# A change to a kernel

A Trainium2 kernel in raw Bass. Each change is traced through the code before it is run; then its result is given, and at the end why.

## The inputs

From the reference program:

~~~python
D_MODEL = 1024
BATCH = 1
SEQ = 512
DEPTH = 2
CHUNK = 64
Q_BLOCK = 128
A_WIDTH = D_MODEL // 2
A_HEADS = 4
A_DK = A_WIDTH // A_HEADS
A_DV = A_WIDTH // A_HEADS
B_WIDTH = D_MODEL - A_WIDTH
B_HEADS = 4
B_HEAD_DIM = B_WIDTH // (2 * B_HEADS)
EVEN_IN = 4 * A_WIDTH + 3 * B_WIDTH
C_HEADS = 16
C_HEAD_DIM = D_MODEL // C_HEADS
ODD_IN = 4 * D_MODEL + C_HEADS
D_FF = -(-8 * D_MODEL // (3 * 256)) * 256
N_EVEN = (DEPTH + 1) // 2
N_ODD = DEPTH // 2
ALPHA = (2 * DEPTH) ** 0.25
BETA = (8 * DEPTH) ** -0.25
MASK_VALUE = -1e30
kernel_name = "hybrid_hgrn2_diffattn_fox_deepnorm"
F32 = jnp.float32
_drawn_inputs = setup_inputs
def setup_inputs(seed: int = 0) -> dict:
    key = jax.random.key(seed)
    ks = jax.random.split(key, 21)
    nrm = lambda k, shape, s: jax.random.normal(k, shape, F32) * s
    d_in = D_MODEL ** -0.5
    return {
        "x": nrm(ks[0], (BATCH, SEQ, D_MODEL), 1.0),
        "even_w_in": nrm(ks[1], (N_EVEN, D_MODEL, EVEN_IN), d_in),
        "even_w_out": nrm(ks[2], (N_EVEN, D_MODEL, D_MODEL), d_in * BETA),
        "hgrn_lb_logits": nrm(ks[3], (N_EVEN, A_WIDTH), 0.1),
        "diff_lq1": nrm(ks[4], (N_EVEN, B_HEAD_DIM), 0.1),
        "diff_lk1": nrm(ks[5], (N_EVEN, B_HEAD_DIM), 0.1),
        "diff_lq2": nrm(ks[6], (N_EVEN, B_HEAD_DIM), 0.1),
        "diff_lk2": nrm(ks[7], (N_EVEN, B_HEAD_DIM), 0.1),
        "hgrn_norm_g": 1.0 + nrm(ks[8], (N_EVEN, A_DV), 0.02),
        "diff_norm_g": 1.0 + nrm(ks[9], (N_EVEN, 2 * B_HEAD_DIM), 0.02),
        "fox_w_in": nrm(ks[10], (N_ODD, D_MODEL, ODD_IN), d_in),
        "fox_w_out": nrm(ks[11], (N_ODD, D_MODEL, D_MODEL), d_in * BETA),
        "fox_b_f": 2.0 + nrm(ks[12], (N_ODD, C_HEADS), 0.1),
        "fox_qnorm_g": 1.0 + nrm(ks[13], (N_ODD, C_HEAD_DIM), 0.02),
        "fox_knorm_g": 1.0 + nrm(ks[14], (N_ODD, C_HEAD_DIM), 0.02),
        "ffn_w1": nrm(ks[15], (DEPTH, D_MODEL, 2 * D_FF), d_in),
        "ffn_w2": nrm(ks[16], (DEPTH, D_FF, D_MODEL), D_FF ** -0.5 * BETA),
        "ln1_g": 1.0 + nrm(ks[17], (DEPTH, D_MODEL), 0.02),
        "ln1_b": nrm(ks[18], (DEPTH, D_MODEL), 0.02),
        "ln2_g": 1.0 + nrm(ks[19], (DEPTH, D_MODEL), 0.02),
        "ln2_b": nrm(ks[20], (DEPTH, D_MODEL), 0.02),
    }
def setup_inputs(seed=0):
    import zlib
    import numpy as np
    out = dict(_drawn_inputs(seed))
    spreads = {}
    factors = {'diff_lq1': 3.054,
     'diff_lk1': 8.0,
     'diff_lq2': 8.0,
     'diff_lk2': 3.491,
     'hgrn_norm_g': 8.0,
     'diff_norm_g': 8.0,
     'fox_b_f': 64.0,
     'fox_qnorm_g': 8.0,
     'fox_knorm_g': 8.0}
    for name, (base, spread) in spreads.items():
        noise = np.random.default_rng([zlib.crc32(name.encode()), seed]).standard_normal(out[name].shape)
        drawn = base * np.exp(spread * noise) if base else spread * noise
        out[name] = __import__('jax').numpy.asarray(drawn.astype(out[name].dtype))
    for name, factor in factors.items():
        out[name] = (out[name] * factor).astype(out[name].dtype)
    return out
~~~

## The kernel

This version passes the check below. Parts that the changes do not touch are left out, as marked.

~~~python
import math
from contextlib import ExitStack
import concourse.bass as bass
from concourse import mybir
F32 = mybir.dt.float32
F32R = mybir.dt.float32r
BF16 = mybir.dt.bfloat16
U16 = mybir.dt.uint16
ALU = mybir.AluOpType
ACT = mybir.ActivationFunctionType
AX_X = mybir.AxisListType.X
P = 128
D = 1024
TS = 512
NT = TS // P
KD = D // P
DEPTH = 2
AH = 4
FH = 16
HD = 64
CHUNK = 64
HA = HD + 2
D_FF = 2816
NF = D_FF // P
ALPHA = (2 * DEPTH) ** 0.25
LAM_INIT = 0.8 - 0.6 * math.exp(-0.3 * 0)
LEVELS = [64, 32, 16, 8, 4, 2, 1]
SLOT = 2048
RAW = 2
RING = 3
PIECES = 4
FOX_ORDER = [("q", 0), ("k", 0), ("v", 0), ("q", 1), ("k", 1), ("v", 1), ("q", 2), ("k", 2),
             ("q", 3), ("k", 3), ("g", 0), ("g", 1)]
FOX_FIRST = 3
QUARTER = 4 * NT
TINY = 2.0 ** -64
LN_EXP = "natural_log_exp_and_others"
def weight_chunks(w):
    out = []
    def feature_major(stage, m, n0):
        out.append((stage, [(0, m[:, n0:n0 + 256].rearrange("(k p) n -> p k n", p=P), KD, 256)], KD * 256))
    def token_major(stage, m, n0, k0, nk, width=512):
        src = m[k0 * P:(k0 + nk) * P, n0:n0 + width].rearrange("(k p) n -> p k n", p=P)
        out.append((stage, [(0, src, nk, width)], nk * width))
    def columns(stage, m, n0):
        token_major(stage, m, n0, 0, 4)
        token_major(stage, m, n0, 4, 4)
    def tail(l, mixer_out):
        for half in range(2):
            columns(f"out{l}", mixer_out, half * 512)
        for j in range(NF):
            w1 = w["ffn_w1"][l].rearrange("(k p) n -> p k n", p=P)
            out.append((f"up{l}", [(0, w1[:, :, j * P:(j + 1) * P], KD, P),
                                   (KD * P, w1[:, :, D_FF + j * P:D_FF + (j + 1) * P], KD, P)], SLOT))
        for half in range(2):
            k0 = 0
            for nk in [2, 4, 4, 4, 4, 4]:
                token_major(f"down{l}", w["ffn_w2"][l], half * 512, k0, nk)
                k0 += nk
    we = w["even_w_in"][0]
    for stage, n0 in (("a_f", 512), ("a_q", 0)):
# ... lines 62 to 64 left out
    for stage, n0 in (("b_q", 2048), ("b_k", 2560)):
# ... lines 66 to 80 left out
def build(nc, w, out):
    chunks = weight_chunks(w)
    stage_chunks = {}
    for c, (stage, _, _) in enumerate(chunks):
        stage_chunks.setdefault(stage, []).append(c)
    with ExitStack() as ctx:
        top = [-(-nc.sbuf_base // 32) * 32]
        def at(name, shape, dt, offset):
            return nc.alloc_sbuf_tensor_at(name, shape, dt, offset=offset)
        def place(name, free, dt, size):
            t = at(name, [P, *free], dt, top[0])
            n = size
            for f in free:
                n *= f
            top[0] += -(-n // 32) * 32
            return t
        x_res = place("x_res", [NT, D], F32, 4)
        xT_hi = place("xT_hi", [KD, TS], F32R, 4)
        xT_lo = place("xT_lo", [KD, TS], F32R, 4)
# ... lines 100 to 102 left out
        ident = place("ident", [P], F32, 4)
# ... lines 104 to 110 left out
        gains = place("gains", [12], F32, 4)
        arena = top[0]
        def take(name, free, dt, at_el):
            t = at(name, [P, *free], dt, arena + 4 * at_el)
            n = 1
            for f in free:
                n *= f
            return t, at_el + n
# ... lines 119 to 141 left out
        v_all, e = take("v_all", [NT, D], F32, e)
        o_fox, e = take("o_fox", [NT, D], F32, e)
        p_fox, e = take("p_fox", [3, TS], F32, e)
        pT_fox, e = take("pT_fox", [2, TS], F32, e)
        qn, e = take("qn", [2, 4, HA], F32, e)
        sq, e = take("sq", [2, 256], F32, e)
        tri, e = take("tri", [P], F32, e)
        ones, e = take("ones", [P], F32, e)
        gate, e = take("gate", [5, NT, FH], F32, e)
        fox_ms, e = take("fox_ms", [2, 3, 4], F32, e)
        bf_row, e = take("bf_row", [FH], F32, e)
        assert e <= 2 * NF * TS, e
        top[0] = arena + 2 * NF * TS * 4
        assert top[0] <= nc.sbuf_top, (top[0], nc.sbuf_top)
        banks = ctx.enter_context(nc.psum_tensor("banks", [P, 8, 512], F32))
        psum = [banks[:, b, :] for b in range(8)]
        def sem(name):
            return ctx.enter_context(nc.semaphore(name))
        w_loaded = [sem(f"w_loaded{i}") for i in range(RAW)]
        hi_ready, lo_ready, w_used = sem("hi_ready"), sem("lo_ready"), sem("w_used")
        consts_in, fox_in, x_in, out_done = sem("consts_in"), sem("fox_in"), sem("x_in"), sem("out_done")
        lam_in = sem("lam_in")
        bank_full = [sem(f"bank{b}_full") for b in range(8)]
        freed = {"act": [sem(f"bank{b}_read_act") for b in range(8)],
                 "dve": [sem(f"bank{b}_read_dve") for b in range(8)]}
        act_step, dve_step = sem("act_step"), sem("dve_step")
        T_hi, T_lo = sem("T_hi"), sem("T_lo")
        S = {}
        def named(*names):
            for n in names:
                S[n] = sem(n)
# ... lines 173 to 180 left out
        PAIR = {(t, t): t for t in range(NT)} | {(0, 1): 4, (1, 2): 5, (2, 3): 6, (0, 2): 7, (1, 3): 8, (0, 3): 9}
        uses, bank_count, last = {}, [0] * 8, [None] * 8
# ... lines 183 to 185 left out
        masks_f32 = bkT[:, :, :].rearrange("p h n -> p (h n)")[:, 0:n_masks * P].rearrange("p (m n) -> p m n", n=P)
        consts = [(ident[:, :], w["c_ident"]), (masks_f32, w["c_masks"]),
                  (gains[:, 0:1], w["hgrn_norm_g"].rearrange("o d -> d o")),
                  (gains[:, 1:2], w["diff_norm_g"].rearrange("o d -> d o")),
                  (gains[0:HD, 4:5], w["fox_qnorm_g"].rearrange("o d -> d o")),
                  (gains[0:HD, 5:6], w["fox_knorm_g"].rearrange("o d -> d o")),
                  (gains[HD:P, 4:6], w["c_ones"][0:P - HD, 0:2]),
                  ]
        consts += [(gains[:, 8 + h:9 + h], w["hgrn_lb_logits"][:, h * P:(h + 1) * P].rearrange("o d -> d o"))
                   for h in range(AH)]
        consts += [(ln_rows[i:i + 1, :], row) for i, row in enumerate(rows)]
        lam_loads = [(bv[:, 0, i * HD:(i + 1) * HD], w[n][0:1, :].to_broadcast([P, HD]))
                     for i, n in enumerate(("diff_lq1", "diff_lk1", "diff_lq2", "diff_lk2"))]
        fox_loads = [(tri[:, :], w["c_tri"]), (ones[:, :], w["c_ones"]),
                     (bf_row[:, :], w["fox_b_f"][0:1, :].to_broadcast([P, FH]))]
        N_CONSTS, N_FOX = len(consts), len(fox_loads)
        block = ctx.enter_context(nc.Block())
        def chunk_at(stage, i=0):
            return stage_chunks[stage][i]
        def hi(c, a, n):
            return w_hi[c % RING][:, a:a + n]
        def lo(c, a, n):
            return w_lo[c % RING][:, a:a + n]
        units = []
# ... lines 210 to 230 left out
        D_UNITS = AH * NT
        gate_pieces = [(c, p) for c in stage_chunks["a_g"] for p in range(PIECES)]
        GATE_AT = len(gate_pieces) + 1
# ... lines 234 to 236 left out
        F_UNITS = 4 * QUARTER
# ... lines 238 to 245 left out
        def heads_at(i):
            if not 0 <= i < len(fox_slots) or fox_slots[i][0] is None:
                return None
            c, p = fox_slots[i][0]
            stage = chunks[c][0]
            if stage[3] not in "qk":
                return None
            part, j = "qk".index(stage[3]), int(stage[4])
            return part, j, p, (2 * j + part) * NT + p
        def group_at(i):
            if not 0 <= i < len(fox_slots) or fox_slots[i][0] is None:
                return None
            c, p = fox_slots[i][0]
            stage = chunks[c][0]
            return (stage, p) if stage[3] in "vg" and stage_chunks[stage][1] == c else None
        def nth(kinds, u):
            return sum(1 for k, _, _ in units[:u] if k in kinds)
        MM = ("diag", "level", "kdec", "kdec2")
        ARG = ("level", "kdec")
        EXP = ("level", "qdec", "kdec")
        DEC = ("level", "qdec", "kdec", "kdec2")
        def groups_of(c):
            stage = chunks[c][0]
            i = stage_chunks[stage].index(c)
            if stage in ("a_f", "a_q", "b_q", "b_k"):
                return [(stage, 2 * i), (stage, 2 * i + 1)]
            if stage == "fox_f" or i % 2 == 1:
                return [(stage, t) for t in range(NT)]
            return []
        def dec_buf(n):
            return o_even[:, 2 + n % 2, 512:D]
        def exp_buf(n):
            return o_even[:, n % 2, 512:D]
        def halves(ap, b):
            return ap.rearrange("p (n two b) -> p n two b", two=2, b=b)
        def fox_gate(half, t):
            return v_all[:, t, 0:512] if half == 0 else qA[:, 0, t, :]
        def silu_buf(j):
            return silu_g[:, j, :]
        def h_buf(j):
            return psum[4 + j % 2]
        @block.tensor
        def _(pe):
            mm = nc.tensor.matmul
            def open_bank(key, bank, reader):
                if last[bank]:
                    who, count = last[bank]
                    pe.wait_ge(freed[who][bank], count)
                read_count[reader][bank] += 1
                bank_count[bank] += 1
                last[bank] = (reader, read_count[reader][bank])
                uses[key] = (bank, bank_count[bank], reader)
                return psum[bank]
            def close_bank(key, ins):
                ins.then_inc(bank_full[uses[key][0]], 1)
            def used_with_bank(c, key):
                chunk_used[c] = (bank_full[uses[key][0]], uses[key][1])
            alone = [0]
            def used_alone(c, ins):
                ins.then_inc(w_used, 1)
                alone[0] += 1
                chunk_used[c] = (w_used, alone[0])
            gid = [0]
            def next_gemm_bank():
                gid[0] += 1
                return (gid[0] - 1) % 4
            def products(acc, l_hi, l_lo, r_hi, r_lo, first, final):
                mm(acc, l_hi, r_lo, start=first, stop=False)
                mm(acc, l_lo, r_hi, start=False, stop=False)
                return mm(acc, l_hi, r_hi, start=False, stop=final)
            def weights_in(c):
                pe.wait_ge(hi_ready, c + 1)
                pe.wait_ge(lo_ready, c + 1)
            def feature_chunk(c, reader):
                stage, _, _ = chunks[c]
                weights_in(c)
                for j, key in enumerate(groups_of(c)):
# ... lines 323 to 332 left out
                    yield
            def token_chunk(c, reader, src_hi, src_lo, k_base, first, final, width=512):
                stage, _, size = chunks[c]
                nk = size // width
                weights_in(c)
                for t in range(NT):
                    key = (stage, t) if not isinstance(final, tuple) else (*final, t)
                    if first:
                        open_bank((stage, "acc", t, c), next_gemm_bank(), reader)
                        acc_bank[t] = uses[(stage, "acc", t, c)]
                    acc = psum[acc_bank[t][0]][:, 0:width]
                    for k in range(nk):
                        tok = slice(t * P, (t + 1) * P)
                        ins = products(acc, src_hi[:, k_base + k, tok], src_lo[:, k_base + k, tok],
                                       hi(c, k * width, width), lo(c, k * width, width),
                                       first and k == 0, bool(final) and k == nk - 1)
                    if final:
                        uses[key] = acc_bank[t]
                        close_bank(key, ins)
                    if t == NT - 1:
                        if final:
                            used_with_bank(c, key)
                        else:
                            used_alone(c, ins)
                    yield
            acc_bank = [None] * NT
            def columns(stage, reader, src_hi=xT_hi, src_lo=xT_lo):
                a, b = stage_chunks[stage]
                yield from token_chunk(a, reader, src_hi, src_lo, 0, True, False)
                yield from token_chunk(b, reader, src_hi, src_lo, 4, False, True)
            def drain(pieces):
                for _ in pieces:
                    pass
            turns = [0]
            def turn_tile(tag, t, src, ready):
                for r in range(2):
                    if r == 0:
                        ready()
                    key = (tag, t, r)
                    acc = open_bank(key, t, "dve")
                    for j in range(4):
                        f = (4 * r + j) * P
                        ins = nc.tensor.transpose(acc[:, j * P:(j + 1) * P], src[:, t, f:f + P], ident[:, :])
                    close_bank(key, ins)
            def wait_tiles(n):
                pe.wait_ge(T_hi, 2 * n)
                pe.wait_ge(T_lo, 2 * n)
            pe.wait_ge(consts_in, 16 * N_CONSTS)
            for t in range(NT):
                turn_tile("x", t, x_res, lambda: pe.wait_ge(x_in, 16))
            turned_tiles = [NT]
            def norm_tail(tag, step, src_tiles):
                for t in range(NT + 2):
                    if t < NT:
                        src_tiles(t)
                    if t >= 2:
                        n = step * NT + t - 1
                        turn_tile(tag, t - 2, x_res, lambda: pe.wait_ge(S["norm_done"], n))
                turned_tiles[0] += NT
            def mixer_out(l):
                o = o_even if l == 0 else o_fox
                for t in range(NT):
                    turn_tile(f"o{l}", t, o, lambda: pe.wait_ge(S["o_ready"], l * NT + t + 1))
                turned_tiles[0] += NT
                wait_tiles(turned_tiles[0])
                a, b, c2, d2 = stage_chunks[f"out{l}"]
                drain(token_chunk(a, "dve", xT_hi, xT_lo, 0, True, False))
                drain(token_chunk(b, "dve", xT_hi, xT_lo, 4, False, (f"out{l}", 0)))
                tail_products((f"out{l}", 1), [(c2, 0), (d2, 4)], xT_hi, xT_lo, f"n1_{l}", 2 * l)
# ... lines 402 to 429 left out
            def swiglu(l):
                wait_tiles(turned_tiles[0])
                for j, c in enumerate(stage_chunks[f"up{l}"]):
                    weights_in(c)
                    for part in range(2):
                        key = (f"up{l}", j, part)
                        acc = open_bank(key, next_gemm_bank(), "act" if part == 0 else "dve")
                        for k in range(KD):
                            a = part * KD * P + k * P
                            ins = products(acc[:, :], hi(c, a, P), lo(c, a, P), xT_hi[:, k, :],
                                           xT_lo[:, k, :], k == 0, k == KD - 1)
                        close_bank(key, ins)
                    used_with_bank(c, key)
                cs = stage_chunks[f"down{l}"]
                pe.wait_ge(S["h_lo"], (l + 1) * NF)
                spread_rows(2 * l + 1)
                k0 = 0
                for i in range(6):
                    drain(token_chunk(cs[i], "dve", hT_hi, hT_lo, k0, i == 0, (f"down{l}", 0) if i == 5 else False))
                    k0 += chunks[cs[i]][2] // 512
                k0 = 0
                for i in range(6, 9):
                    drain(token_chunk(cs[i], "dve", hT_hi, hT_lo, k0, i == 6, False))
                    k0 += chunks[cs[i]][2] // 512
                parts = []
                for i in range(9, 12):
                    parts.append((cs[i], k0))
                    k0 += chunks[cs[i]][2] // 512
                tail_products((f"down{l}", 1), parts, hT_hi, hT_lo, f"n2_{l}", 2 * l + 1, acc_open=True)
            def spread_rows(n):
                for i in range(4):
                    key = ("rows", n, i)
                    acc = open_bank(key, 4 + i, "dve")
                    row = 2 * n + i // 2
                    sel = ident[0:8, row:row + 1].to_broadcast([8, P])
                    close_bank(key, mm(acc[:, :], sel, ln_rows[0:8, (i % 2) * 512:(i % 2) * 512 + 512],
                                       start=True, stop=True))
# ... lines 467 to 469 left out
            def unit_products(u):
# ... lines 471 to 490 left out
                if kind == "kdec2":
                    pe.wait_ge(S["dec_done"], nth(DEC, u) + 1)
                    for i, t in enumerate((2, 3, 3)):
                        ins = mm(acc[:, i * P:(i + 1) * P], k_dec2[:, i, :], q_dec[:, t * P:(t + 1) * P],
# ... lines 495 to 497 left out
                if kind == "value":
                    acc = open_bank(("value", h), 6 + h % 2, "dve")
                    pe.wait_ge(S["merge_done"], 10 * (h + 1))
                    pe.wait_ge(S["i_done"], NT)
                    for t in range(NT):
                        for s in range(t + 1):
# ... lines 504 to 519 left out
            for stage in ("a_i", "b_q", "b_k", "b_v"):
                drain(pieces[stage])
            pe.wait_ge(S["bq_done"], 4)
            pe.wait_ge(S["bk_done"], 4)
            pe.wait_ge(S["bv_done"], 4)
            N = D_UNITS
            gen = columns("a_g", "act")
            for s in range(N + 3):
# ... lines 528 to 541 left out
                if 2 <= s < N + 2:
                    u = s - 2
                    i = u % NT
                    pe.wait_ge(S["mix_done"], u + 1)
                    acc = open_bank(("pT", u), 2 if wide and u % 2 else 6, "act")
                    for j in range(i + 1):
# ... lines 548 to 550 left out
                if s >= 3:
                    u = s - 3
                    h, i = u // NT, u % NT
                    pe.wait_ge(S["pT_done"], u + 1)
                    acc = open_bank(("diff", u), 3 if wide and u % 2 else 7, "dve")
                    for j in range(i + 1):
                        ins = mm(acc[:, 0:P], pT_diff[:, u % 2, j * P:(j + 1) * P], bv[:, j, h * P:(h + 1) * P],
                                 start=j == 0, stop=j == i)
                    close_bank(("diff", u), ins)
            spread_rows(0)
            mixer_out(0)
            swiglu(0)
            wait_tiles(turned_tiles[0])
            drain(token_chunk(stage_chunks["fox_f"][0], "dve", xT_hi, xT_lo, 0, True, True, FH))
            pe.wait_ge(fox_in, 16 * N_FOX)
            def turn_heads(part, j, t, n):
                pe.wait_ge(S["qn_done"], n + 1)
                key = ("heads", n)
                acc = open_bank(key, 7, "act")
                for i in range(4):
                    ins = nc.tensor.transpose(acc[0:HA, i * P:(i + 1) * P], qn[:, n % 2, i, :], ident[:, :])
                close_bank(key, ins)
            def gates():
                acc = open_bank("cum", 6, "dve")
                pe.wait_ge(S["logf_done"], 1)
                for t in range(NT):
                    for s in range(t + 1):
                        ins = mm(acc[:, t * FH:(t + 1) * FH], (tri if s == t else ones)[:, :], gate[:, 2, s, :],
                                 start=s == 0, stop=s == t)
                close_bank("cum", ins)
            running = {}
            for i, (piece, s) in enumerate(fox_slots):
                if piece:
                    stage = chunks[piece[0]][0]
                    if stage not in running:
# ... lines 586 to 596 left out
                if s < F_UNITS:
# ... lines 598 to 600 left out
                    if s % QUARTER == 0:
                        pe.wait_ge(S["qA_done"], 2 * NT * (j + 1))
                        pe.wait_ge(S["v_done"], NT * (j // 2 + 1))
                    acc = open_bank(("fs", s), 7 if s > 3 * QUARTER and s % 2 else 4, "act")
                    mm(acc[:, 0:n], qA[0:HA, j % 2, h % 4, i * P:(i + 1) * P], kA[0:HA, j % 2, h % 4, 0:n],
                       start=True, stop=False)
                    close_bank(("fs", s), mm(acc[:, n - P:n], ident_bf[:, :], fox_mask[:, :], start=False, stop=True))
                if 2 <= s < F_UNITS + 2:
                    u = s - 2
                    i = u % NT
                    pe.wait_ge(S["fexp"], u + 1)
                    acc = open_bank(("fT", u), 5, "act")
                    for j in range(i + 1):
# ... lines 614 to 616 left out
                if s >= 3:
                    u = s - 3
                    h, i = u // NT, u % NT
                    pe.wait_ge(S["fpT"], u + 1)
                    acc = open_bank(("fv", u), 6, "dve")
                    for j in range(i + 1):
# ... lines 623 to 631 left out
        def _(sp):
            sp.dma_start(x_res[:, :, :], w["x"][0].rearrange("(t p) d -> p t d", p=P)).then_inc(x_in, 16)
            def load(c):
                if c >= RAW:
                    sp.wait_ge(lo_ready, c - RAW + 1)
                for off, src, a, b in chunks[c][1]:
                    dst = w_raw[c % RAW][:, off:off + a * b].rearrange("p (a b) -> p a b", a=a)
                    sp.dma_start(dst, src).then_inc(w_loaded[c % RAW], 16)
            load(0)
            for dst, src in consts:
                sp.dma_start(dst, src).then_inc(consts_in, 16)
            for dst, src in lam_loads:
                sp.dma_start(dst, src).then_inc(lam_in, 16)
            for c in range(1, len(chunks)):
                if c == chunk_at("fox_f") + RAW:
                    sp.wait_ge(S["norm_done"], 2 * NT)
                    for dst, src in fox_loads:
                        sp.dma_start(dst, src).then_inc(fox_in, 16)
                load(c)
            o = out[0].rearrange("(t p) d -> p t d", p=P)
            for t in range(NT):
                sp.wait_ge(S["norm_done"], 3 * NT + t + 1)
                sp.dma_start(o[:, t, :], x_res[:, t, :]).then_inc(out_done, 16)
            sp.wait_ge(out_done, 16 * NT)
        @block.gpsimd
        def _(pool):
            for c, (_, _, size) in enumerate(chunks):
                pool.wait_ge(hi_ready, c + 1)
                if c >= RING:
                    pool.wait_ge(*chunk_used[c - RING])
                for a in range(0, size, 1024):
                    n = min(1024, size - a)
                    ins = nc.gpsimd.tensor_tensor(w_lo[c % RING][:, a:a + n], w_raw[c % RAW][:, a:a + n],
                                                  w_hi[c % RING][:, a:a + n].bitcast(F32), ALU.subtract)
                ins.then_inc(lo_ready, 1)
        def reader_of(eng, counts):
            def full(key):
                bank, n, _ = uses[key]
                eng.wait_ge(bank_full[bank], n)
                return psum[bank]
            def chain(ins, s):
                ins.then_inc(s, 1)
                counts[id(s)] = counts.get(id(s), 0) + 1
                eng.wait_ge(s, counts[id(s)])
            return full, chain
        @block.scalar
        def _(act):
# ... lines 679 to 686 left out
            for c, (_, loads, _) in enumerate(chunks):
                loaded[c % RAW] += 16 * len(loads)
                need.append(loaded[c % RAW])
            def hi_upto(n):
                while rounded[0] < min(n, len(chunks)):
                    c = rounded[0]
                    act.wait_ge(w_loaded[c % RAW], need[c])
                    if c >= RING:
                        act.wait_ge(*chunk_used[c - RING])
                    size = chunks[c][2]
                    chain(fn(w_hi[c % RING][:, 0:size], w_raw[c % RAW][:, 0:size], ACT.Copy), hi_ready)
                    rounded[0] += 1
            def split_hi(tag, t):
                for r in range(2):
                    acc = full((tag, t, r))
                    dst = xT_hi[:, 4 * r:4 * r + 4, t * P:(t + 1) * P]
                    src = acc[:, :].rearrange("p (k n) -> p k n", k=4)
                    if tag == "o0":
                        chain(fn(dst, src, ACT.Copy, scale=gains[:, r:r + 1]), T_hi)
                    else:
                        chain(fn(dst, src, ACT.Copy), T_hi)
            roots = [0]
            def root(dst, src, arg_sem, n, done):
                act.wait_ge(arg_sem, n)
                step(fn(dst, src, ACT.Ln))
                chain(fn(dst, dst, ACT.Exp, scale=-0.5), done)
            def evac(key, dst, src_fn, func=ACT.Copy):
                acc = full(key)
                release(fn(dst, src_fn(acc), func), key)
# ... lines 716 to 720 left out
            for t in range(NT):
                split_hi("x", t)
                hi_upto(3)
            def projected(stage, dst, func):
                for h in range(AH):
                    hi_upto(stage_chunks[stage][h // 2] + 3)
                    evac((stage, h), dst[:, h, :], whole, func)
# ... lines 728 to 784 left out
            N = D_UNITS
# ... lines 786 to 829 left out
            def mixer_tail(l):
                for t in range(NT):
                    split_hi(f"o{l}", t)
                hi_upto(stage_chunks[f"out{l}"][0] + 3)
                hi_upto(stage_chunks[f"out{l}"][2] + 2)
                hi_upto(stage_chunks[f"up{l}"][0] + 1)
                norm_act(f"n1_{l}", 2 * l, stage_chunks[f"up{l}"][0])
            def norm_act(tag, step_n, after):
                nc.scalar.preload_act_table_set(LN_EXP)
                for t in range(NT):
                    root(stats[:, t, 14:15], stats[:, t, 13:14], S["ln_arg"], AH + step_n * NT + t + 1, S["ln_done"])
                    if t >= 1:
                        if t == NT - 1:
                            hi_upto(after + 1)
                        split_hi(tag, t - 1)
                hi_upto(after + 2)
                split_hi(tag, NT - 1)
                hi_upto(after + 3)
            def swiglu_act(l):
                for j, c in enumerate(stage_chunks[f"up{l}"]):
                    hi_upto(c + 2)
                    acc = full((f"up{l}", j, 0))
                    release(fn(silu_buf(j), acc[:, :], ACT.Silu), (f"up{l}", j, 0))
                    act.sem_inc(S["silu_done"], 1)
                    hi_upto(c + 3)
                    if j >= 1:
                        act.wait_ge(S["h_mul"], l * NF + j)
                        chain(fn(hT_hi[:, j - 1, :], h_buf(j - 1), ACT.Copy), S["h_hi"])
                act.wait_ge(S["h_mul"], l * NF + NF)
                chain(fn(hT_hi[:, NF - 1, :], h_buf(NF - 1), ACT.Copy), S["h_hi"])
                cs = stage_chunks[f"down{l}"]
                hi_upto(cs[-1] + 1)
                norm_act(f"n2_{l}", 2 * l + 1, cs[-1] + 1)
            mixer_tail(0)
            swiglu_act(0)
            act.wait_ge(S["f_arg"], 1)
            chain(fn(gate[:, 1, :, :], gate[:, 1, :, :], ACT.Exp), S["f_exp"])
            act.wait_ge(S["f_arg"], 2)
            nc.scalar.preload_act_table_set("natural_log")
            chain(fn(gate[:, 1, :, :], gate[:, 1, :, :], ACT.Ln), S["f_ln"])
            nc.scalar.preload_act_table_set(LN_EXP)
            for i, (piece, s) in enumerate(fox_slots):
                if i == 0:
                    continue
                if piece and piece[1] == 1:
                    hi_upto(piece[0] + 3)
# ... lines 876 to 928 left out
        def _(dve):
# ... lines 930 to 935 left out
            split = [0]
            def split_lo(tag, t):
                for r in range(2):
                    split[0] += 1
                    acc = full((tag, t, r))
                    dve.wait_ge(T_hi, split[0])
                    tok = slice(t * P, (t + 1) * P)
                    dst = xT_lo[:, 4 * r:4 * r + 4, tok]
                    high = xT_hi[:, 4 * r:4 * r + 4, tok].bitcast(F32)
                    src = acc[:, :].rearrange("p (k n) -> p k n", k=4)
                    if tag == "o0":
                        ins = stt(dst, src, gains[:, r:r + 1], high, ALU.mult, ALU.subtract)
                    else:
                        ins = tt(dst, src, high, ALU.subtract)
                    release(ins, (tag, t, r))
                    dve.sem_inc(T_lo, 1)
            def free_now(key):
                s = freed["dve"][uses[key][0]]
                counts[id(s)] = counts.get(id(s), 0) + 1
                dve.sem_inc(s, 1)
            def refine(r, var, tmp):
                step(tt(tmp, r, r, ALU.mult))
                step(tt(tmp, tmp, var, ALU.mult))
                step(ts(tmp, tmp, -0.5, 1.5, ALU.mult, ALU.add))
                step(tt(r, r, tmp, ALU.mult))
# ... lines 961 to 1081 left out
            U = len(units)
# ... lines 1083 to 1090 left out
            N = D_UNITS
# ... lines 1092 to 1124 left out
            dve.sem_inc(S["o_ready"], NT)
            def add_left(key, t, half):
                xs = x_res[:, t, half * 512:(half + 1) * 512]
                release(stt(xs, xs, ALPHA, full(key)[:, :], ALU.mult, ALU.add), key)
                step(v.bn_stats(stats[:, t, 6 * half:6 * half + 6], xs))
            def norm(tag, name, n):
                for t in range(NT):
# ... lines 1132 to 1142 left out
                    xs = x_res[:, t, :].rearrange("p (a b) -> p a b", a=2)
                    step(stt(xs, xs, st[:, 12:13], banks[:, 4:6, :], ALU.subtract, ALU.mult))
                    chain(stt(xs, xs, r, banks[:, 6:8, :], ALU.mult, ALU.add), S["norm_done"])
                    if t == NT - 1:
                        for i in range(4):
                            free_now(("rows", n, i))
                    if t >= 1:
                        split_lo(tag, t - 1)
                split_lo(tag, NT - 1)
            def mixer_tail(l):
                for t in range(NT):
                    split_lo(f"o{l}", t)
                for t in range(NT):
                    add_left((f"out{l}", 0, t), t, 0)
                norm(f"n1_{l}", (f"out{l}",), 2 * l)
            def swiglu_dve(l):
                for j in range(NF):
                    dve.wait_ge(S["silu_done"], l * NF + j + 1)
                    if j >= 2:
                        dve.wait_ge(S["h_hi"], l * NF + j - 1)
                    acc = full((f"up{l}", j, 1))
                    release(tt(h_buf(j), silu_buf(j), acc[:, :], ALU.mult), (f"up{l}", j, 1))
                    dve.sem_inc(S["h_mul"], 1)
                    if j >= 1:
                        lo_h(l, j - 1)
                lo_h(l, NF - 1)
                for t in range(NT):
                    add_left((f"down{l}", 0, t), t, 0)
                norm(f"n2_{l}", (f"down{l}",), 2 * l + 1)
            def lo_h(l, j):
                dve.wait_ge(S["h_hi"], l * NF + j + 1)
                chain(tt(hT_lo[:, j, :], h_buf(j), hT_hi[:, j, :].bitcast(F32), ALU.subtract), S["h_lo"])
            mixer_tail(0)
            swiglu_dve(0)
            dve.wait_ge(fox_in, 16 * N_FOX)
            for t in range(NT):
                key = ("fox_f", t)
                release(tt(gate[:, 0, t, :], full(key)[:, 0:FH], bf_row[:, :], ALU.add), key)
            step(ts(gate[:, 1, :, :], gate[:, 0, :, :], -1.0, None, ALU.mult))
            chain(tt(gate[:, 1, :, :], gate[:, 1, :, :], gate[:, 0, :, :], ALU.min), S["f_arg"])
            dve.wait_ge(S["f_exp"], 1)
            chain(ts(gate[:, 1, :, :], gate[:, 1, :, :], 1.0, None, ALU.add), S["f_arg"])
            dve.wait_ge(S["f_ln"], 1)
            step(ts(gate[:, 0, :, :], gate[:, 0, :, :], 0.0, None, ALU.min))
            chain(tt(gate[:, 2, :, :], gate[:, 0, :, :], gate[:, 1, :, :], ALU.subtract), S["logf_done"])
            step(v.memset(qn[:, :, :, HD:HA], 1.0))
            def square_sums(part, j, t, n):
                dve.wait_ge(S["sq_done"], n + 1)
                m = fox_ms[:, n % 2, :, :]
                step(v.tensor_reduce(m[:, 0, :], sq[:, n % 2, :].rearrange("p (h d) -> p h d", h=4), AX_X, ALU.add))
                chain(ts(m[:, 0, :], m[:, 0, :], 1.0 / HD, 1e-6, ALU.mult, ALU.add), S["qvar"])
            def fox_heads(part, j, t, n):
# ... lines 1195 to 1198 left out
                if n >= 2:
                    full(("heads", n - 2))
                q = qn[:, n % 2, :, :]
                release(tt(q[:, :, 0:HD], full(key)[:, 0:256].rearrange("p (h d) -> p h d", h=4),
                           m[:, 1, :].unsqueeze(2).to_broadcast([P, 4, HD]), ALU.mult), key)
                if n == 0:
                    cum = full("cum")[:, 0:NT * FH].rearrange("p (t h) -> p t h", t=NT)
                    step(v.tensor_copy(gate[:, 3, :, :], cum))
                    release(ts(gate[:, 4, :, :], cum, -1.0, None, ALU.mult), "cum")
                hs = slice(4 * j, 4 * j + 4)
                step(v.tensor_copy(q[:, :, HD + part], gate[:, 3 + part, t, hs]))
                chain(v.memset(q[:, :, HD + 1 - part], 1.0), S["qn_done"])
            def gate_fox(half, t, done):
                dve.wait_ge(S["g_done"], half + 1)
                o = o_fox[:, t, half * 512:(half + 1) * 512]
                chain(tt(o, o, fox_gate(half, t), ALU.mult), done)
            for i, (piece, s) in enumerate(fox_slots):
# ... lines 1216 to 1241 left out
_INS = ["x", "even_w_in", "even_w_out", "hgrn_lb_logits", "diff_lq1", "diff_lk1", "diff_lq2", "diff_lk2",
        "hgrn_norm_g", "diff_norm_g", "fox_w_in", "fox_w_out", "fox_b_f", "fox_qnorm_g", "fox_knorm_g",
        "ffn_w1", "ffn_w2", "ln1_g", "ln1_b", "ln2_g", "ln2_b"]
def _constants():
# ... lines 1246 to 1250 left out
    for n, z in enumerate(LEVELS):
        same = i[:, None] // (2 * z) == i[None, :] // (2 * z)
        masks[:, 2 + n, :] = same & (i[:, None] % (2 * z) < z) & (i[None, :] % (2 * z) >= z)
    return {
        "c_ident": np.eye(P, dtype=np.float32),
        "c_masks": masks,
        "c_tri": (i[:, None] <= i[None, :]).astype(np.float32),
        "c_ones": np.ones((P, P), np.float32),
    }
def kernel(**inputs):
    import numpy as _np
    import concourse.bacc as _bacc
    from concourse import mybir as _mybir
    from concourse.bass_utils import run_bass_kernel_spmd as _run
    nc = _bacc.Bacc("TRN2", target_bir_lowering=False, num_devices=1)
    arrays, args = {}, {}
    for name, a in [(n, inputs[n]) for n in _INS] + list(_constants().items()):
        a = _np.ascontiguousarray(a)
        arrays[f"in_{name}_dram"] = a
        args[name] = nc.dram_tensor(f"in_{name}_dram", a.shape, _mybir.dt.from_np(a.dtype),
                                    kind="ExternalInput").ap()
    out = nc.dram_tensor("out_0_dram", (1, TS, D), F32, kind="ExternalOutput").ap()
    build(nc, args, out)
    r = _run(nc, [arrays], core_ids=[0])
    return r.results[0]["out_0_dram"]
~~~

## The check

Each version is built for the chip and then run in the instruction-level simulator with its race detector on. The run must end, and the outputs must be finite and agree with the reference within bounds. A version can fail by a data race, a semaphore race, a deadlock, NaN or inf, wrong values, a read of memory that it has not written, or a refusal by the build. The simulator fills memory that was never written with NaN and refuses most reads of bytes that still belong to an earlier tile.

## Change 1, to the kernel above

~~~diff
--- before.py
+++ after.py
@@ -145,11 +145,9 @@
         pT_fox, e = take("pT_fox", [2, TS], F32, e)
         qn, e = take("qn", [2, 4, HA], F32, e)
         sq, e = take("sq", [2, 256], F32, e)
-        tri, e = take("tri", [P], F32, e)
-        ones, e = take("ones", [P], F32, e)
-        gate, e = take("gate", [5, NT, FH], F32, e)
+        gate_T, e = take("gate_T", [2, TS], F32, e)
+        cum, e = take("cum", [2, NT, FH], F32, e)
         fox_ms, e = take("fox_ms", [2, 3, 4], F32, e)
-        bf_row, e = take("bf_row", [FH], F32, e)
         assert e <= 2 * NF * TS, e
         top[0] = arena + 2 * NF * TS * 4
         assert top[0] <= nc.sbuf_top, (top[0], nc.sbuf_top)
@@ -159,7 +157,7 @@
             return ctx.enter_context(nc.semaphore(name))
         w_loaded = [sem(f"w_loaded{i}") for i in range(RAW)]
         hi_ready, lo_ready, w_used = sem("hi_ready"), sem("lo_ready"), sem("w_used")
-        consts_in, fox_in, x_in, out_done = sem("consts_in"), sem("fox_in"), sem("x_in"), sem("out_done")
+        consts_in, x_in, out_done = sem("consts_in"), sem("x_in"), sem("out_done")
         lam_in = sem("lam_in")
         bank_full = [sem(f"bank{b}_full") for b in range(8)]
         freed = {"act": [sem(f"bank{b}_read_act") for b in range(8)],
@@ -189,16 +187,15 @@
                   (gains[:, 1:2], w["diff_norm_g"].rearrange("o d -> d o")),
                   (gains[0:HD, 4:5], w["fox_qnorm_g"].rearrange("o d -> d o")),
                   (gains[0:HD, 5:6], w["fox_knorm_g"].rearrange("o d -> d o")),
-                  (gains[HD:P, 4:6], w["c_ones"][0:P - HD, 0:2]),
+                  (gains[0:FH, 6:7], w["fox_b_f"].rearrange("o d -> d o")),
+                  (gains[HD:P, 4:6], w["c_ones"][HD:P, :]), (gains[0:FH, 2:4], w["c_ones"][0:FH, :]),
                   ]
         consts += [(gains[:, 8 + h:9 + h], w["hgrn_lb_logits"][:, h * P:(h + 1) * P].rearrange("o d -> d o"))
                    for h in range(AH)]
         consts += [(ln_rows[i:i + 1, :], row) for i, row in enumerate(rows)]
         lam_loads = [(bv[:, 0, i * HD:(i + 1) * HD], w[n][0:1, :].to_broadcast([P, HD]))
                      for i, n in enumerate(("diff_lq1", "diff_lk1", "diff_lq2", "diff_lk2"))]
-        fox_loads = [(tri[:, :], w["c_tri"]), (ones[:, :], w["c_ones"]),
-                     (bf_row[:, :], w["fox_b_f"][0:1, :].to_broadcast([P, FH]))]
-        N_CONSTS, N_FOX = len(consts), len(fox_loads)
+        N_CONSTS = len(consts)
         block = ctx.enter_context(nc.Block())
         def chunk_at(stage, i=0):
             return stage_chunks[stage][i]
@@ -269,7 +266,7 @@
             i = stage_chunks[stage].index(c)
             if stage in ("a_f", "a_q", "b_q", "b_k"):
                 return [(stage, 2 * i), (stage, 2 * i + 1)]
-            if stage == "fox_f" or i % 2 == 1:
+            if i % 2 == 1:
                 return [(stage, t) for t in range(NT)]
             return []
         def dec_buf(n):
@@ -364,12 +361,12 @@
                 for _ in pieces:
                     pass
             turns = [0]
-            def turn_tile(tag, t, src, ready):
+            def turn_tile(tag, t, src, ready, first_bank):
                 for r in range(2):
                     if r == 0:
                         ready()
                     key = (tag, t, r)
-                    acc = open_bank(key, t, "dve")
+                    acc = open_bank(key, first_bank + r, "dve")
                     for j in range(4):
                         f = (4 * r + j) * P
                         ins = nc.tensor.transpose(acc[:, j * P:(j + 1) * P], src[:, t, f:f + P], ident[:, :])
@@ -379,7 +376,7 @@
                 pe.wait_ge(T_lo, 2 * n)
             pe.wait_ge(consts_in, 16 * N_CONSTS)
             for t in range(NT):
-                turn_tile("x", t, x_res, lambda: pe.wait_ge(x_in, 16))
+                turn_tile("x", t, x_res, lambda: pe.wait_ge(x_in, 16), 2 * t)
             turned_tiles = [NT]
             def norm_tail(tag, step, src_tiles):
                 for t in range(NT + 2):
@@ -387,12 +384,12 @@
                         src_tiles(t)
                     if t >= 2:
                         n = step * NT + t - 1
-                        turn_tile(tag, t - 2, x_res, lambda: pe.wait_ge(S["norm_done"], n))
+                        turn_tile(tag, t - 2, x_res, lambda: pe.wait_ge(S["norm_done"], n), (0, 0, 2, 4)[t - 2])
                 turned_tiles[0] += NT
             def mixer_out(l):
                 o = o_even if l == 0 else o_fox
                 for t in range(NT):
-                    turn_tile(f"o{l}", t, o, lambda: pe.wait_ge(S["o_ready"], l * NT + t + 1))
+                    turn_tile(f"o{l}", t, o, lambda: pe.wait_ge(S["o_ready"], l * NT + t + 1), 2 * (t % 2))
                 turned_tiles[0] += NT
                 wait_tiles(turned_tiles[0])
                 a, b, c2, d2 = stage_chunks[f"out{l}"]
@@ -561,8 +558,14 @@
             mixer_out(0)
             swiglu(0)
             wait_tiles(turned_tiles[0])
-            drain(token_chunk(stage_chunks["fox_f"][0], "dve", xT_hi, xT_lo, 0, True, True, FH))
-            pe.wait_ge(fox_in, 16 * N_FOX)
+            c = chunk_at("fox_f")
+            weights_in(c)
+            acc = open_bank("fox_f", 6, "dve")
+            for k in range(KD):
+                ins = products(acc[0:FH, :], hi(c, k * FH, FH), lo(c, k * FH, FH), xT_hi[:, k, :], xT_lo[:, k, :],
+                               k == 0, k == KD - 1)
+            close_bank("fox_f", ins)
+            used_with_bank(c, "fox_f")
             def turn_heads(part, j, t, n):
                 pe.wait_ge(S["qn_done"], n + 1)
                 key = ("heads", n)
@@ -574,9 +577,8 @@
                 acc = open_bank("cum", 6, "dve")
                 pe.wait_ge(S["logf_done"], 1)
                 for t in range(NT):
-                    for s in range(t + 1):
-                        ins = mm(acc[:, t * FH:(t + 1) * FH], (tri if s == t else ones)[:, :], gate[:, 2, s, :],
-                                 start=s == 0, stop=s == t)
+                    ins = nc.tensor.transpose(acc[:, t * FH:(t + 1) * FH], gate_T[0:FH, 0, t * P:(t + 1) * P],
+                                              ident[0:FH, 0:FH])
                 close_bank("cum", ins)
             running = {}
             for i, (piece, s) in enumerate(fox_slots):
@@ -643,10 +645,6 @@
             for dst, src in lam_loads:
                 sp.dma_start(dst, src).then_inc(lam_in, 16)
             for c in range(1, len(chunks)):
-                if c == chunk_at("fox_f") + RAW:
-                    sp.wait_ge(S["norm_done"], 2 * NT)
-                    for dst, src in fox_loads:
-                        sp.dma_start(dst, src).then_inc(fox_in, 16)
                 load(c)
             o = out[0].rearrange("(t p) d -> p t d", p=P)
             for t in range(NT):
@@ -837,12 +835,14 @@
             def norm_act(tag, step_n, after):
                 nc.scalar.preload_act_table_set(LN_EXP)
                 for t in range(NT):
+                    if t == NT - 1:
+                        hi_upto(after + 1)
                     root(stats[:, t, 14:15], stats[:, t, 13:14], S["ln_arg"], AH + step_n * NT + t + 1, S["ln_done"])
-                    if t >= 1:
-                        if t == NT - 1:
-                            hi_upto(after + 1)
-                        split_hi(tag, t - 1)
-                hi_upto(after + 2)
+                    if t == NT - 1:
+                        hi_upto(after + 2)
+                    if t >= 2:
+                        split_hi(tag, t - 2)
+                split_hi(tag, NT - 2)
                 split_hi(tag, NT - 1)
                 hi_upto(after + 3)
             def swiglu_act(l):
@@ -863,10 +863,9 @@
             mixer_tail(0)
             swiglu_act(0)
             act.wait_ge(S["f_arg"], 1)
-            chain(fn(gate[:, 1, :, :], gate[:, 1, :, :], ACT.Exp), S["f_exp"])
-            act.wait_ge(S["f_arg"], 2)
+            step(fn(gate_T[0:FH, 1, :], gate_T[0:FH, 1, :], ACT.Exp))
             nc.scalar.preload_act_table_set("natural_log")
-            chain(fn(gate[:, 1, :, :], gate[:, 1, :, :], ACT.Ln), S["f_ln"])
+            chain(fn(gate_T[0:FH, 1, :], gate_T[0:FH, 1, :], ACT.Ln, bias=gains[0:FH, 2:3]), S["f_ln"])
             nc.scalar.preload_act_table_set(LN_EXP)
             for i, (piece, s) in enumerate(fox_slots):
                 if i == 0:
@@ -1146,8 +1145,9 @@
                     if t == NT - 1:
                         for i in range(4):
                             free_now(("rows", n, i))
-                    if t >= 1:
-                        split_lo(tag, t - 1)
+                    if t >= 2:
+                        split_lo(tag, t - 2)
+                split_lo(tag, NT - 2)
                 split_lo(tag, NT - 1)
             def mixer_tail(l):
                 for t in range(NT):
@@ -1174,17 +1174,12 @@
                 chain(tt(hT_lo[:, j, :], h_buf(j), hT_hi[:, j, :].bitcast(F32), ALU.subtract), S["h_lo"])
             mixer_tail(0)
             swiglu_dve(0)
-            dve.wait_ge(fox_in, 16 * N_FOX)
-            for t in range(NT):
-                key = ("fox_f", t)
-                release(tt(gate[:, 0, t, :], full(key)[:, 0:FH], bf_row[:, :], ALU.add), key)
-            step(ts(gate[:, 1, :, :], gate[:, 0, :, :], -1.0, None, ALU.mult))
-            chain(tt(gate[:, 1, :, :], gate[:, 1, :, :], gate[:, 0, :, :], ALU.min), S["f_arg"])
-            dve.wait_ge(S["f_exp"], 1)
-            chain(ts(gate[:, 1, :, :], gate[:, 1, :, :], 1.0, None, ALU.add), S["f_arg"])
+            z, e = gate_T[0:FH, 0, :], gate_T[0:FH, 1, :]
+            release(ts(z, full("fox_f")[0:FH, :], gains[0:FH, 6:7], None, ALU.add), "fox_f")
+            chain(stt(e, z, -1.0, z, ALU.mult, ALU.min), S["f_arg"])
+            step(ts(z, z, 0.0, None, ALU.min))
             dve.wait_ge(S["f_ln"], 1)
-            step(ts(gate[:, 0, :, :], gate[:, 0, :, :], 0.0, None, ALU.min))
-            chain(tt(gate[:, 2, :, :], gate[:, 0, :, :], gate[:, 1, :, :], ALU.subtract), S["logf_done"])
+            chain(v.tensor_tensor_scan(z, z, e, 0.0, ALU.add, ALU.subtract), S["logf_done"])
             step(v.memset(qn[:, :, :, HD:HA], 1.0))
             def square_sums(part, j, t, n):
                 dve.wait_ge(S["sq_done"], n + 1)
@@ -1202,11 +1197,11 @@
                 release(tt(q[:, :, 0:HD], full(key)[:, 0:256].rearrange("p (h d) -> p h d", h=4),
                            m[:, 1, :].unsqueeze(2).to_broadcast([P, 4, HD]), ALU.mult), key)
                 if n == 0:
-                    cum = full("cum")[:, 0:NT * FH].rearrange("p (t h) -> p t h", t=NT)
-                    step(v.tensor_copy(gate[:, 3, :, :], cum))
-                    release(ts(gate[:, 4, :, :], cum, -1.0, None, ALU.mult), "cum")
+                    sums = full("cum")[:, 0:NT * FH].rearrange("p (t h) -> p t h", t=NT)
+                    step(v.tensor_copy(cum[:, 0, :, :], sums))
+                    release(ts(cum[:, 1, :, :], sums, -1.0, None, ALU.mult), "cum")
                 hs = slice(4 * j, 4 * j + 4)
-                step(v.tensor_copy(q[:, :, HD + part], gate[:, 3 + part, t, hs]))
+                step(v.tensor_copy(q[:, :, HD + part], cum[:, part, t, hs]))
                 chain(v.memset(q[:, :, HD + 1 - part], 1.0), S["qn_done"])
             def gate_fox(half, t, done):
                 dve.wait_ge(S["g_done"], half + 1)
@@ -1254,8 +1249,7 @@
     return {
         "c_ident": np.eye(P, dtype=np.float32),
         "c_masks": masks,
-        "c_tri": (i[:, None] <= i[None, :]).astype(np.float32),
-        "c_ones": np.ones((P, P), np.float32),
+        "c_ones": np.ones((P, 2), np.float32),
     }
 def kernel(**inputs):
     import numpy as _np
~~~

### Trace

1. Hunks in order.
 - Arena: `tri`, `ones`, `gate`, `bf_row` go; `gate_T` [2,512] and `cum` [2,4,16] come; `fox_ms` shifts.
 - `fox_in` goes. `consts` gains `gains[0:FH,6:7]` and `gains[0:FH,2:4]`, and `c_ones` is now [128,2]. `groups_of` loses `fox_f`.
 - `turn_tile` takes `first_bank`: x uses `2*t`, norm `(0,0,2,4)`, mixer `2*(t%2)`.
 - PE computes `fox_f` feature-major in bank 6; `gates` becomes four transposes.
 - SP loses the fox loads.
 - `norm_act` and `norm` delay each split by one more tile, and `hi_upto` calls move.
 - ACT does Exp, then Ln with a bias; DVE does the gate with a scan; `fox_heads` reads `cum`.

2. Space. Removed: 128+128+320+16 = 592 elements. Added: 1024+128 = 1152, so growth is 560 elements (2240 bytes). The printed takes give 4096+4096+1536+1024+528+512 = 11792, then 1152+24. The starting `e` (qA, kA and others) is left out; at 4096 elements each for qA and kA the end is 21160 against 22528. The total cannot be fully formed; nothing printed breaks the assertion.

3. Arena overlap. The region also holds `hT_hi` and `hT_lo`. Can DVE write `gate_T` while PE still reads hT? The first write is `release(ts(z, full("fox_f")...`, which waits for bank 6 to be filled by PE matmuls issued after all down products. The Trainium skill's TensorE page says matmuls start and complete in program order, so hT is no longer being read. The removed DMA loads take their guard and the `fox_in` waits (PE and DVE) with them; both waits are deleted in the diff.

4. Banks for x: tile 0 to 0,1; tile 1 to 2,3; tile 2 to 4,5; tile 3 to 6,7. Each is a first use, so `last` is None. ACT reads first, DVE waits `T_hi`, and its release frees the bank. The next `open_bank` on each of 4 to 7 waits for that count, since `last` is filled by PE as it is traced.

5. Norm banks. Gemm banks come from `gid % 4`; printed uses come in fours (swiglu 44, each half 4), and dropping the four for `fox_f` keeps the phase. `feature_chunk` and `tail_products` are partly left out.
 PE t=2: `src_tiles(2)`, then tile 0 to banks 0 and 1, needing `norm_done` of tile 0 and bank 1 freed by `add_left` of half-1 tile 1. Would DVE stall before that? Formerly it would have met `split_lo(0)` at t=1 after tile 1's norm; now it reaches `split_lo(0)` only at t=2, after `add_left` for tiles 1 and 2, whose products precede the turn on PE. No cycle.
 PE t=3: `src_tiles(3)`, then tile 1 into 0,1, waiting for `split_lo(0)`, which DVE performs at t=2 after ACT's `split_hi(0)`, itself after root 2. That chain does not need tile 1.
 PE t=4: tile 2 into 2,3; bank 3 is freed by DVE's `add_left` of tile 3 at t=3. PE t=5: tile 3 into 4,5, waiting on the rows freed by `free_now` at DVE t=3, which comes before the remaining splits.

6. Are the freed counts met in the order PE numbers them? Bank 0: gemm tile 0, turn 0, turn 1; DVE: `add_left` 0, split 0, split 1. Bank 1: gemm tile 1, turn 0, turn 1; DVE: `add_left` 1 precedes split 0. Bank 4: rows, then turn 3; DVE the same. ACT splits in order 0,1,2,3, and DVE counts `T_hi` in that order.

7. Banks 4,5 also carry `h_buf`, outside `open_bank`. Could DVE's first `h_buf(0)` write hit a turned tile? DVE runs it after `split_lo(3)`, whose `T_hi` wait proves ACT's read is done. Later `spread_rows` waits `h_lo` for all 22. Safe, also by the PSUM page's bank rule: ACT on bank 5 and DVE on bank 4 are different banks.

8. Mixer tiles: 0 and 2 in 0,1; 1 and 3 in 2,3. Tile 2 waits for split 0; DVE's `mixer_tail` splits in order without needing later tiles. No stall.

9. ACT's moved rounding. For n2, `hi_upto(after + 1)` now precedes root 3 and needs `chunk_used` of the third-last down chunk, used through tile 3. Does PE's `src_tiles(3)` need ACT at that point? It follows turn 0 only, which needs `norm_done` of tile 0 and `add_left` 1; both precede. Loads need `lo_ready` of the last down chunk, whose ring slot depends on an earlier half-1 chunk. `hi_upto(after + 2)` follows root 3, which already implies tile 3's products. For n1 the first call is a no-op, because `mixer_tail` did it.

10. `fox_f`: stationary `hi(c, k*FH, FH)` is [128,16], moving is [128,512], and the output [16,512] fits bank 6 exactly. Same weight layout as `token_chunk` at width 16. Bank 6's last user is the rows, freed. `used_with_bank` gives later chunks a monotone `bank_full[6]` count.

11. Gate arithmetic. z = f+b with b per partition at `gains[0:16,6:7]`, shape [16,1]. `e = min(-z,z)`; Exp, then Ln with bias 1 from `gains[0:16,2:3]`, loaded under `consts_in`, on which PE waits before its work, so the chain to ACT is ordered. Might hidden lines reuse gains columns 2, 3 or 6? The printed code uses 0, 1, 4, 5 and 8 to 11; hidden ones cannot be checked. ACT steps before Ln and chains `f_ln`; DVE clamps z meanwhile, a different row. The scan gives state + z - e, an inclusive running sum equal to the old tri/ones product. With b near 128, Exp gives about 0 and Ln(1) is about 0: finite. The scan in place reads each element before writing it.

12. `gates`: [16,128] by identity [16,16] gives [128,16], written to column slices 0, 16, 32, 48 of bank 6. Nothing accumulates, so packing four transposes is legal per the PSUM page. `open_bank` waits for `fox_f` to be freed, and DVE releases it before `logf_done`. DVE copies sums to `cum` at n=0 before the first read `cum[:, part, t, hs]`; the negated half is released and waited like the old one. Partly hidden `fox_heads` lines remain unseen.

13. Weighing. No failing place was found on the printed lines. The riskiest access is turned tile 1 reusing banks 0,1, closed by `if t >= 2: split_lo(tag, t - 2)` with the `freed` wait. Remaining doubt: hidden users of gains columns, of removed names, and the arena total. The forecast is that the version will pass.

Verdict before the run: it passes the check (chance of passing: 83 in 100).

### Result

The version passed the check.

## Why change 1 passed

A near version was refused by the build:

~~~text
ValueError: Your last dimension for in_c_ones_dram ap.ap=[[2, 16]] isn't contiguous! This results in O(n) DMAs for 1 element each. Fix or silence with `dma_start(..., allow_slow_non_contiguous=True)` or `with nc.allow_non_contiguous_dma(reason=...)`, which add [1, 1] padding
  line 1267, in kernel: build(nc, args, out)
  line 633, in build: @block.sync
  line 644, in _: sp.dma_start(dst, src).then_inc(consts_in, 16)
~~~

From that version to this one:

~~~diff
--- before.py
+++ after.py
@@ -189,5 +189,5 @@
                   (gains[0:HD, 5:6], w["fox_knorm_g"].rearrange("o d -> d o")),
                   (gains[0:FH, 6:7], w["fox_b_f"].rearrange("o d -> d o")),
-                  (gains[HD:P, 4:6], w["c_ones"][HD:P, :]), (gains[0:FH, 7:8], w["c_ones"][0:FH, 0:1]),
+                  (gains[HD:P, 4:6], w["c_ones"][HD:P, :]), (gains[0:FH, 2:4], w["c_ones"][0:FH, :]),
                   ]
         consts += [(gains[:, 8 + h:9 + h], w["hgrn_lb_logits"][:, h * P:(h + 1) * P].rearrange("o d -> d o"))
@@ -866,5 +866,5 @@
             step(fn(gate_T[0:FH, 1, :], gate_T[0:FH, 1, :], ACT.Exp))
             nc.scalar.preload_act_table_set("natural_log")
-            chain(fn(gate_T[0:FH, 1, :], gate_T[0:FH, 1, :], ACT.Ln, bias=gains[0:FH, 7:8]), S["f_ln"])
+            chain(fn(gate_T[0:FH, 1, :], gate_T[0:FH, 1, :], ACT.Ln, bias=gains[0:FH, 2:3]), S["f_ln"])
             nc.scalar.preload_act_table_set(LN_EXP)
             for i, (piece, s) in enumerate(fox_slots):
~~~

The easiest place to break was the new constant load for the `Ln` bias. `c_ones` shrank to `np.ones((P, 2), np.float32)`, so its rows are two elements long. The near version loaded `w["c_ones"][0:FH, 0:1]`: one element out of each two-element row, a pattern the message prints as `[[2, 16]]`. The builder refuses that because the last dimension is not contiguous. This version loads `(gains[0:FH, 2:4], w["c_ones"][0:FH, :])`, which takes whole rows, and the bias reads `gains[0:FH, 2:3]`, one of the two columns filled. The rule comes from the message; the DMA page agrees that a non-contiguous last dimension lowers to one descriptor per element.

The other risk is bank reuse after the splits were delayed. Tile 1 of a norm turns into banks 0 and 1, which tile 0 still holds. PE waits in `open_bank` for the `freed` count, and DVE reaches `split_lo(tag, t - 2)` at t=2 without needing tile 1's turn. In the gate, DVE's `release(ts(z, ...` and `chain(stt(e, ...` precede `f_arg`, and the scan waits for `f_ln`. The run ended with matching values, so these orders held in the simulator.

On a chip. No chip run of this version is shown, and a pass in the simulator leaves that open.

The trace in hindsight. The forecast was right. Steps 5, 6 and 11 carry it: the bank order and the gate arithmetic. The trace never tested whether the new `c_ones` slices are legal for a DMA; step 11 only says the ones are "loaded under `consts_in`", so the risk that stopped the near version was not closed. Step 9 is right that for n2 `hi_upto(after + 1)` needs `chunk_used` of the third-last down chunk: `after` is `cs[-1] + 1`, and that chunk's ring slot was held by `cs[-3]`. It is off by one in "Loads need `lo_ready` of the last down chunk": `load(c)` waits for `lo_ready` of chunk `c - RAW`, so the load of chunk `cs[-1] + 1` waits for `cs[-2]`. The ring slot of `cs[-2]` also came from an earlier half-1 chunk, so the argument holds. The result settles the doubts on the arena total and hidden `gains` columns.

To carry over. When a constant array is narrowed, check each DMA that slices it: in a raw Bass kernel like this one, unless a non-contiguous DMA is allowed as the message says, the last dimension sliced from DRAM must stay contiguous, for instance by taking whole rows and letting the reader pick a column.
